# A change to a kernel

A Trainium2 kernel in Tile. Each change is traced through the code before it is run; then its result is given, and at the end why.

## The inputs

From the reference program:

~~~python
D_MODEL = 1024
BATCH = 1
SEQ = 1024
DEPTH = 2
N_META = 16
N_EVEN = (DEPTH + 1) // 2
N_ODD = DEPTH // 2
LRU_WIDTH = D_MODEL // 2
LRU_HEADS = 4
LRU_HEAD_DIM = LRU_WIDTH // LRU_HEADS
CONV_WIDTH = 4
LRU_C = 8.0
MLA_HEADS = 8
MLA_NOPE = 64
MLA_ROPE = 32
MLA_V = 64
MLA_Q_RANK = D_MODEL // 4
MLA_KV_RANK = D_MODEL // 8
ATTN_BLOCK = 128
EVEN_IN = 2 * LRU_WIDTH + MLA_Q_RANK + MLA_KV_RANK + MLA_ROPE
EVEN_MIX = LRU_WIDTH + MLA_HEADS * MLA_V
RET_HEADS = 4
RET_QK_DIM = D_MODEL // RET_HEADS
RET_V_DIM = 2 * RET_QK_DIM
RET_CHUNK = 128
RET_IN = 2 * RET_HEADS * RET_QK_DIM + 2 * RET_HEADS * RET_V_DIM
RET_MIX = RET_HEADS * RET_V_DIM
D_FF = 4 * D_MODEL
ROPE_BASE = 10000.0
DN_ALPHA = (2 * DEPTH) ** 0.25
DN_BETA = (8 * DEPTH) ** -0.25
EPS = 1e-5
NEG_INF = -1e30
kernel_name = 'hybrid_rglru_mla_retention_deepnorm'
_drawn_inputs = setup_inputs
def setup_inputs(seed: int = 0) -> dict:
    key = jax.random.key(seed)
    ks = iter(jax.random.split(key, 40))
    f32 = jnp.float32
    def nrm(shape, scale):
        return jax.random.normal(next(ks), shape, f32) * scale
    u = jax.random.uniform(next(ks), (N_EVEN, LRU_WIDTH), f32, minval=0.9, maxval=0.999)
    a_base = u ** (1.0 / LRU_C)
    lru_lambda = jnp.log(a_base) - jnp.log1p(-a_base)
    return {
        'x': nrm((BATCH, SEQ, D_MODEL), 1.0),
        'meta_tokens': nrm((N_META, D_MODEL), 1.0),
        'ev_w_in': nrm((N_EVEN, D_MODEL, EVEN_IN), D_MODEL ** -0.5),
        'ev_conv_w': nrm((N_EVEN, CONV_WIDTH, LRU_WIDTH), CONV_WIDTH ** -0.5),
        'ev_conv_b': nrm((N_EVEN, LRU_WIDTH), 0.02),
        'ev_w_rg_a': nrm((N_EVEN, LRU_HEADS, LRU_HEAD_DIM, LRU_HEAD_DIM), LRU_HEAD_DIM ** -0.5),
        'ev_b_rg_a': nrm((N_EVEN, LRU_WIDTH), 0.02),
        'ev_w_rg_x': nrm((N_EVEN, LRU_HEADS, LRU_HEAD_DIM, LRU_HEAD_DIM), LRU_HEAD_DIM ** -0.5),
        'ev_b_rg_x': nrm((N_EVEN, LRU_WIDTH), 0.02),
        'ev_lru_lambda': lru_lambda,
        'ev_q_norm_g': 1.0 + nrm((N_EVEN, MLA_Q_RANK), 0.02),
        'ev_w_uq': nrm((N_EVEN, MLA_Q_RANK, MLA_HEADS * (MLA_NOPE + MLA_ROPE)), MLA_Q_RANK ** -0.5),
        'ev_kv_norm_g': 1.0 + nrm((N_EVEN, MLA_KV_RANK), 0.02),
        'ev_w_ukv': nrm((N_EVEN, MLA_KV_RANK, MLA_HEADS * (MLA_NOPE + MLA_V)), MLA_KV_RANK ** -0.5),
        'ev_w_out': nrm((N_EVEN, EVEN_MIX, D_MODEL), DN_BETA * EVEN_MIX ** -0.5),
        'od_w_in': nrm((N_ODD, D_MODEL, RET_IN), D_MODEL ** -0.5),
        'od_w_out': nrm((N_ODD, RET_MIX, D_MODEL), DN_BETA * RET_MIX ** -0.5),
        'ln_mix_g': 1.0 + nrm((DEPTH, D_MODEL), 0.02),
        'ln_mix_b': nrm((DEPTH, D_MODEL), 0.02),
        'mlp_w1': nrm((DEPTH, D_MODEL, D_FF), D_MODEL ** -0.5),
        'mlp_w2': nrm((DEPTH, D_FF, D_MODEL), DN_BETA * D_FF ** -0.5),
        'ln_mlp_g': 1.0 + nrm((DEPTH, D_MODEL), 0.02),
        'ln_mlp_b': nrm((DEPTH, D_MODEL), 0.02),
    }
def setup_inputs(seed=0):
    import zlib
    import numpy as np
    out = dict(_drawn_inputs(seed))
    spreads = {}
    factors = {'ev_conv_b': 23.232,
     'ev_b_rg_a': 200.0,
     'ev_b_rg_x': 200.0,
     'ev_q_norm_g': 8.0,
     'ev_kv_norm_g': 8.0,
     'ev_w_rg_a': 30.456,
     'ev_lru_lambda': 23.488,
     'ev_conv_w': 8.0,
     'ev_w_rg_x': 8.0}
    for name, (base, spread) in spreads.items():
        noise = np.random.default_rng([zlib.crc32(name.encode()), seed]).standard_normal(out[name].shape)
        drawn = base * np.exp(spread * noise) if base else spread * noise
        out[name] = __import__('jax').numpy.asarray(drawn.astype(out[name].dtype))
    for name, factor in factors.items():
        out[name] = (out[name] * factor).astype(out[name].dtype)
    return out
~~~

## The kernel

This version passes the check below. Parts that the changes do not touch are left out, as marked.

~~~python
import math
from collections import deque
import numpy as np
import concourse.bass as bass
import concourse.tile as tile
from concourse import mybir
F32 = mybir.dt.float32
F32R = mybir.dt.float32r
AF = mybir.ActivationFunctionType
ALU = mybir.AluOpType
AX = mybir.AxisListType
P = 128
D = 1024
KT = D // P
META = 16
SEQ = 1024
T = META + SEQ
LRU = 512
HEADS = 8
RET = 4
FF = 4096
NB = FF // 512
ALPHA = 4.0 ** 0.25
EPS = 1e-5
SCALE = 96.0 ** -0.5
SLOT = T
NSLOT = 50
SPANS = [(0, 348), (348, 694), (694, 1040)]
HALVES = [(0, 512), (512, 1024)]
CHUNKS = [(0, 272), (272, 528), (528, 784), (784, 1040)]
CHUNKS_X = [(0, 256), (256, 512), (512, 768), (768, 1024)]
ATOK = [(128 * i, min(128 * i + 128, T)) for i in range(9)]
PARAMS = [
    ("cw", 16), ("cb", 4), ("ba", 4), ("bx", 4), ("lam", 4), ("qg", 2), ("kg", 1),
    ("g00", 8), ("b00", 8), ("g01", 8), ("b01", 8), ("g10", 8), ("b10", 8), ("g11", 8), ("b11", 8),
]
CONSTS = [("ident", 128), ("ones", 128), ("amask", 128), ("rmask", 128), ("ks", 36), ("eps", 1)]
def _offsets(fields):
    at, out = 0, {}
    for name, n in fields:
        out[name] = (at, n)
        at += n
    return out, at
def _mtiles(w):
    k, m = w.shape
    return np.ascontiguousarray(
        w.reshape(k // P, P, m // P, P).transpose(2, 1, 0, 3).reshape(m // P, P, k))
def _cols(v):
    return v.reshape(-1, P).T
def _rope_tables(half):
    inv = (10000.0 ** (-np.arange(half, dtype=np.float32) / np.float32(half)).astype(np.float64)).astype(np.float32)
    ang = (np.arange(T, dtype=np.float32)[:, None] * inv[None, :]).astype(np.float64)
    return np.cos(ang).astype(np.float32).T, np.sin(ang).astype(np.float32).T
def _shape_constants():
    out = {}
    c = np.zeros((P, _offsets(CONSTS)[1]), np.float32)
    off = _offsets(CONSTS)[0]
    def put(name, v):
        a, n = off[name]
        c[:, a:a + n] = v
    idx = np.arange(P)
    put("ident", np.eye(P, dtype=np.float32))
    put("ones", 1.0 / D)
    put("amask", np.where(idx[None, :] <= idx[:, None], 0.0, -1e30))
    put("rmask", np.where(idx[None, :] >= idx[:, None], 1.0, 0.0))
    put("eps", EPS)
    lg = np.log((1.0 - 2.0 ** (-5.0 - np.arange(RET))).astype(np.float32)).astype(np.float64)
    ks = np.zeros((P, RET, 9))
    for j, (a, b) in enumerate(ATOK):
        ks[:b - a, :, j] = np.exp(-lg[None, :] * np.arange(a, b)[:, None]) / 16.0
    put("ks", ks.reshape(P, 36))
    out["consts"] = c
    co, si = _rope_tables(16)
    out["rope32"] = np.stack([np.tile(np.concatenate([co, co]), (4, 1)),
                              np.tile(np.concatenate([-si, si]), (4, 1))])
    co, si = _rope_tables(128)
    out["ropek"] = np.stack([co, si])
    g = np.exp(lg[:, None] * np.arange(META, T)[None, :])
    q = np.stack([co[:, META:], si[:, META:]]).astype(np.float64)
    out["ropeq"] = (q[None] * g[:, None, None, :]).astype(np.float32)
    return {k: np.ascontiguousarray(v, np.float32) for k, v in out.items()}
def _lay_out(inp):
    a = {}
    h = np.concatenate([inp["meta_tokens"], inp["x"][0]], axis=0)
    a["xT"] = h.reshape(T, KT, P).transpose(1, 2, 0)
    w = inp["ev_w_in"][0]
    a["win"] = _mtiles(w[:, :1408])
# ... lines 88 to 111 left out
    p = [_cols(inp["ev_conv_w"][0][j]) for j in range(4)]
    p += [_cols(inp[n][0]) for n in ("ev_conv_b", "ev_b_rg_a", "ev_b_rg_x", "ev_lru_lambda", "ev_q_norm_g", "ev_kv_norm_g")]
    for l in range(2):
        p += [_cols(inp[n][l]) for n in ("ln_mix_g", "ln_mix_b", "ln_mlp_g", "ln_mlp_b")]
    a["params"] = np.concatenate(p, axis=1)
    return {k: np.ascontiguousarray(v) for k, v in a.items()}
class _Slot:
    def __init__(self, t, i):
        self.t, self.i = t, i
    def __getitem__(self, key):
        return self.t[key]
    @property
    def f(self):
        return self.t.bitcast(F32)
class _Trunk:
    def __init__(self, tc, d, out, scratch, spill):
        self.tc, self.nc, self.d, self.out, self.scratch, self.spill = tc, tc.nc, d, out, scratch, spill
        self.n = 0
    def run(self):
        tc = self.tc
        with tc.tile_pool(name="const", bufs=1) as cp, tc.tile_pool(name="slots", bufs=1) as sp, \
                tc.tile_pool(name="psum", bufs=1, space=bass.MemoryType.PSUM) as pp:
            self.cp, self.sp, self.pp = cp, sp, pp
            self.free = deque(range(NSLOT))
            self.rr = {}
            self.plan()
            self.constants()
            x = self.load_x()
            y, acc = self.even_mixer(x)
            x, acc = self.mlp(0, y, acc, T, SPANS, CHUNKS, keep=False)
            x, acc = self.odd_mixer(x)
            self.mlp(1, x, acc, SEQ, HALVES, CHUNKS_X, keep=False, last=True)
    def name(self, s):
        self.n += 1
        return f"{s}_{self.n}"
    def slot(self, dt=F32, shape=(P, SLOT), rows=P):
        i = self.free.popleft()
        return _Slot(self.sp.tile(list(shape), dt, name=self.name("s"), tag=f"u{i}"), i)
    def drop(self, *slots):
        for s in slots:
            self.free.append(s.i)
    def bank(self, cls):
        i = self.rr.get(cls, 0)
        self.rr[cls] = i + 1
        tag = {"a": ("s0", "s1"), "b": ("s2", "s3"), "t": ("t0", "t1"),
               "all": ("s0", "s1", "s2", "s3")}[cls]
        tag = tag[i % len(tag)]
        shape = [P, 2, 512] if tag[0] == "t" else [P, 512]
        return self.pp.tile(shape, F32, name=self.name("p"), tag=tag)
    def plan(self):
        d = self.d
        u = []
        u += [d["win"][m] for m in (8, 9, 10)] + [d["wkpe"]]
        u += [d["win"][m] for m in (4, 5, 6, 7, 0)] + [d["wrg"]]
        u += [d["win"][m] for m in (1, 2, 3)] + [d["wuqp"], d["wuqn"], d["wukv"]]
        u += [d["wout0"][m] for m in range(8)]
        def mlp(l):
            w1 = [[d[f"w1_{l}"][4 * b + i] for i in range(4)] for b in range(NB)]
            w2 = [[d[f"w2_{l}"][4 * b + i] for i in range(4)] for b in range(NB)]
            o = list(w1[0])
            for b in range(NB):
                if b + 1 < NB:
                    o += w1[b + 1]
                o += w2[b]
            return o
        u += mlp(0)
        for h in range(RET):
            u += [d["wv1"][4 * h + i] for i in range(4)]
            u += [d["wk1"][2 * h + i] for i in range(2)]
            u += [d["wq1"][2 * h + i] for i in range(2)]
            u += [d["wg1"][4 * h + i] for i in range(4)]
        u += [d["wo1a"][m] for m in range(8)]
        u += [d["wo1b"][m] for m in range(8)]
        u += mlp(1)
        self.units = u
        self.raw, self.ready = {}, {}
        self.n_raw = self.n_ready = self.n_used = 0
    def _load(self):
        i = self.n_raw
        src = self.units[i]
        s = self.slot(F32, (P, 1024))
        n = src.shape[-1]
        self.nc.sync.dma_start(s[:, :n], src)
        self.raw[i] = (s, n)
        self.n_raw += 1
    def _split(self):
        i = self.n_ready
        s, n = self.raw.pop(i)
        hi, lo = self.slot(F32R, (P, 1024)), self.slot(F32R, (P, 1024))
        self.round(hi[:, :n], s[:, :n])
        self.nc.vector.tensor_sub(lo[:, :n], s[:, :n], hi.f[:, :n])
        self.drop(s)
        self.ready[i] = (hi, lo)
        self.n_ready += 1
    def round(self, out, in_):
        self.nc.scalar.copy(out, in_)
    def ahead(self, reserve, splits=3, raws=2):
        end = len(self.units)
        while self.n_ready < min(end, self.n_used + splits):
            need = 2 + (1 if self.n_raw <= self.n_ready else 0)
            if len(self.free) < need + reserve:
                break
            if self.n_raw <= self.n_ready:
                self._load()
            self._split()
        while self.n_raw < min(end, self.n_ready + raws) and len(self.free) > reserve:
            self._load()
    def weight(self, reserve=4, splits=2, raws=2):
        i = self.n_used
        if self.n_raw <= i:
            self._load()
        if self.n_ready <= i:
            self._split()
        self.n_used += 1
        self.ahead(reserve, splits, raws)
        return self.ready.pop(i)
    def mm3(self, ps, pairs):
        n = len(pairs)
        for i, ((wh, wl), (xh, xl)) in enumerate(pairs):
            self.nc.tensor.matmul(ps, wh, xh, start=(i == 0), stop=False)
            self.nc.tensor.matmul(ps, wh, xl, start=False, stop=False)
            self.nc.tensor.matmul(ps, wl, xh, start=False, stop=(i == n - 1))
    def gemm(self, ps, w, x, lo, hi, kts=None, k0=0):
        kts = range(len(x)) if kts is None else kts
        self.mm3(ps, [((w[0][:, (k0 + k) * P:(k0 + k + 1) * P], w[1][:, (k0 + k) * P:(k0 + k + 1) * P]),
                       (x[k][0][:, lo:hi], x[k][1][:, lo:hi])) for k in kts])
    def split(self, src, hi, lo, hif, lo_eng=None):
        self.round(hi, src)
        (lo_eng or self.nc.vector).tensor_sub(lo, src, hif)
    def constants(self):
        nc, d = self.nc, self.d
        for key, fields in (("params", PARAMS), ("consts", CONSTS)):
            off, n = _offsets(fields)
            t = self.cp.tile([P, n], F32, name=key)
            nc.gpsimd.dma_start(t, d[key])
            for name, (a, w) in off.items():
                setattr(self, name, t[:, a:a + w])
    def load_x(self):
# ... lines 250 to 252 left out
        for k in range(KT):
            raw, hi, lo = self.slot(), self.slot(F32R), self.slot(F32R)
            (nc.sync if k % 2 else nc.scalar).dma_start(raw[:, :], self.d["xT"][k])
            if k == 1:
                self._split()
            if k % 2 == 0:
                nc.gpsimd.tensor_scalar(hi[:, :], raw[:, :], 1.0, 0.0, ALU.mult, ALU.add)
            else:
                nc.scalar.copy(hi[:, :], raw[:, :])
            nc.vector.tensor_sub(lo[:, :], raw[:, :], hi.f)
            self.drop(raw)
            x.append((hi, lo))
        return x
    def rstd(self, ps, scale, y, t, v):
        nc = self.nc
        nc.scalar.activation(y, ps, AF.Abs_reciprocal_sqrt, scale=scale, bias=self.eps)
        nc.vector.tensor_scalar(v, ps, -0.5 * scale, -0.5 * EPS, ALU.mult, ALU.add)
        nc.vector.tensor_mul(t, y, y)
        nc.vector.tensor_mul(t, t, v)
        nc.vector.scalar_tensor_tensor(y, t, 1.5, y, ALU.add, ALU.mult)
        return y
    def layer_norm(self, acc, lo, hi, g, b, x, keep, out=None):
        nc = self.nc
        w = hi - lo
        cols = slice(lo, hi)
        tmp, tmp2 = self.slot(), self.slot()
        s1 = tmp[:, 0:w]
        nc.gpsimd.tensor_add(s1, acc[0][:, cols], acc[1][:, cols])
        for m in range(2, KT):
            nc.gpsimd.tensor_add(s1, s1, acc[m][:, cols])
        st = self.bank("t")
        mean, var = st[:, 0, :w], st[:, 1, :w]
        nc.tensor.matmul(mean, self.ones, s1, start=True, stop=True)
        q = [tmp2[:, 0:w], tmp2[:, 272:272 + w], tmp2[:, 544:544 + w], tmp[:, 272:272 + w]]
        for m in range(KT):
            nc.vector.tensor_sub(acc[m][:, cols], acc[m][:, cols], mean)
        for m in range(4):
            nc.scalar.activation(q[m], acc[m][:, cols], AF.Square)
# ... lines 291 to 312 left out
    def rows_of(self, x, func=AF.Copy, reserve=6):
        nc = self.nc
        w = self.weight(reserve=reserve)
        t = self.slot()
        for lo, hi in SPANS:
            ps = self.bank("all")[:, :hi - lo]
            self.gemm(ps, w, x, lo, hi)
            nc.scalar.activation(t[:, lo:hi], ps, func)
        self.drop(*w)
        return t
    def rope_tables(self):
        cs, sn = self.slot(), self.slot()
        self.nc.sync.dma_start(cs[:, :], self.d["rope32"][0])
        self.nc.sync.dma_start(sn[:, :], self.d["rope32"][1])
        return cs, sn
    def even_mixer(self, x):
# ... lines 329 to 333 left out
        kp, kph, kpl = self.slot(), self.slot(F32R), self.slot(F32R)
        for lo, hi in SPANS:
# ... lines 336 to 346 left out
        kn = self.latents(lat[2:], self.kg, 8.0)
        conv, split = [], []
        for m in range(4):
# ... lines 350 to 355 left out
            self.drop(src)
            conv.append(c)
        gate = [self.rows_of(x, AF.Gelu_apprx_tanh, 4)]
        wr = self.weight(reserve=4)
        rs, xs = [], []
        for m in range(4):
# ... lines 362 to 365 left out
            for lo, hi in SPANS:
                for j, (t, b) in enumerate(((r, self.ba), (i, self.bx))):
                    ps = self.bank("all")[:, :hi - lo]
                    self.gemm(ps, wr, [(ch, cl)], lo, hi, k0=2 * m + j)
                    nc.scalar.activation(t[:, lo:hi], ps, AF.Sigmoid, bias=b[:, m:m + 1])
            self.drop(ch, cl)
            nc.gpsimd.tensor_mul(i[:, :], i[:, :], c[:, :])
            self.drop(c)
            rs.append(r)
            xs.append(i)
        self.drop(*wr)
        gate += [self.rows_of(x, AF.Gelu_apprx_tanh, 1) for _ in range(3)]
# ... lines 378 to 381 left out
        for m in range(4):
            a = self.slot()
            nc.scalar.activation(a[:, :], rs[m][:, :], AF.Exp, scale=sp8n[:, m:m + 1])
            nc.scalar.activation(rs[m][:, :], rs[m][:, :], AF.Tanh, scale=sp8[:, m:m + 1])
            av.append(a)
        for m in range(4):
            r, a, i = rs[m], av[m], xs[m]
# ... lines 389 to 393 left out
            nc.vector.tensor_tensor_scan(u[:, :], a[:, :], i[:, :], 0.0, ALU.mult, ALU.add)
            nc.gpsimd.tensor_mul(gate[m][:, :], gate[m][:, :], u[:, :])
            nc.sync.dma_start(self.spill[m], gate[m][:, :])
            self.drop(u, r, a, i, gate[m])
        y = self.attention(q, kn[0], kph, kpl)
        self.ahead(reserve=20)
        out = []
        for m in range(4):
            t = self.slot()
            nc.sync.dma_start(t[:, :], self.spill[m])
            h, l = self.slot(F32R), self.slot(F32R)
            self.split(t[:, :], h[:, :], l[:, :], h.f)
            self.drop(t)
            out.append((h, l))
        return self.out_proj(out + y)
    def softplus8(self):
        nc = self.nc
        t = self.cp.tile([P, 28], F32, name="sp")
        e, s, q, r, m, a, b = (t[:, 4 * i:4 * i + 4] for i in range(7))
        nc.scalar.activation(e, self.lam, AF.Abs)
        nc.scalar.activation(e, e, AF.Exp, scale=-1.0)
        nc.vector.tensor_scalar(s, e, 2.0, None, ALU.add)
        nc.vector.reciprocal(s, s)
        nc.vector.tensor_mul(s, s, e)
        nc.vector.tensor_mul(q, s, s)
        nc.vector.memset(r, 1.0 / 17)
        for n in (15, 13, 11, 9, 7, 5, 3, 1):
            nc.vector.tensor_mul(r, r, q)
            nc.vector.tensor_scalar(r, r, 1.0 / n, None, ALU.add)
        nc.vector.tensor_mul(r, r, s)
        nc.vector.tensor_scalar(m, self.lam, -1.0, 0.0, ALU.mult, ALU.max)
        nc.vector.tensor_scalar(r, r, 2.0, None, ALU.mult)
        nc.vector.tensor_add(m, m, r)
        nc.vector.tensor_scalar(a, m, 8.0, None, ALU.mult)
        nc.vector.tensor_scalar(b, m, -8.0, None, ALU.mult)
        return a, b
    def latents(self, lat, g, scale):
# ... lines 431 to 437 left out
        for lo, hi in SPANS:
            ps = self.bank("all")[:, :hi - lo]
            nc.tensor.matmul(ps, self.ones, s[:, lo:hi], start=True, stop=True)
            r = self.rstd(ps, scale, u[:, 0:hi - lo], u[:, 348:348 + hi - lo], s[:, lo:hi])
            for i, t in enumerate(lat):
                nc.vector.scalar_tensor_tensor(t[:, lo:hi], t[:, lo:hi], g[:, i:i + 1], r, ALU.mult, ALU.mult)
                h, l = out[i]
# ... lines 445 to 447 left out
    def queries(self, qn):
# ... lines 449 to 452 left out
        for j in range(2):
            f, h, l = self.slot(), self.slot(F32R), self.slot(F32R)
            for lo, hi in SPANS:
                t = self.bank("t")
                for n in range(2):
                    ps = t[:, n, :hi - lo]
# ... lines 459 to 462 left out
            nc.vector.tensor_add(f[:, :], f[:, :], h.f)
            nc.scalar.copy(h[:, :], f[:, :])
            nc.vector.tensor_sub(l[:, :], f[:, :], h.f)
            self.drop(f)
            pe.append((h, l))
        self.drop(*w, cs, sn)
        w = self.weight(reserve=12, splits=1, raws=0)
        q = []
        for g in range(4):
            ab = [(self.slot(F32R), self.slot(F32R)) for _ in range(2)]
            for lo, hi in SPANS:
                ps = self.bank("all")[:, :hi - lo]
                self.mm3(ps, [((w[0][:, 512 * k + 128 * g:][:, :P], w[1][:, 512 * k + 128 * g:][:, :P]),
                               (qn[k][0][:, lo:hi], qn[k][1][:, lo:hi])) for k in range(2)])
                self.nope(ps, ab, lo, hi)
            for e in range(2):
                j = (2 * g + e) % 4
                for n in range(2):
                    nc.gpsimd.dma_start(ab[e][n][64:96, :], pe[g // 2][n][32 * j:32 * j + 32, :])
            q += ab
        self.drop(*w)
        for t in pe + qn:
            self.drop(*t)
        return q
    def keys(self, kn, w, g, kph, kpl):
        ab = [(self.slot(F32R), self.slot(F32R)) for _ in range(2)]
        for e in range(2):
            for n, t in enumerate((kph, kpl)):
                self.nc.gpsimd.dma_start(ab[e][n][64:96, :], t[64:96, :])
        for lo, hi in SPANS:
            ps = self.bank("a")[:, :hi - lo]
            self.mm3(ps, [((w[0][:, 128 * g:128 * g + P], w[1][:, 128 * g:128 * g + P]),
                           (kn[0][:, lo:hi], kn[1][:, lo:hi]))])
            self.nope(ps, ab, lo, hi)
        return ab
    def attention(self, q, kn, kph, kpl):
        w = self.weight(reserve=50)
        ks, vs, y, todo = {}, {}, [], []
        ks[0] = self.keys(kn, w, 0, kph, kpl)
        vs[0] = self.values(kn, w, 0)
        for g in range(4):
            down, up = list(range(8, -1, -1)), list(range(9))
            for a, b in zip(down, up):
                todo += [(g, 0, a), (g, 1, b)]
        n = len(todo)
        p, pt, ops, left = {}, {}, {}, {}
        for g in range(4):
            for e in range(2):
                left[g, e] = [4, 4, 1]
        for t in range(-3, n):
            if 0 <= t + 3 < n:
                g, e, i = todo[t + 3]
                if g % 2 == 0 and g // 2 not in vs:
                    vs[g // 2] = self.values(kn, w, g // 2)
                if g not in ks:
                    ks[g] = self.keys(kn, w, g, kph, kpl)
                p[t + 3] = self.softmax(q[2 * g + e], ks[g][e], i)
            if 0 <= t + 1 < n:
                g, e, i = todo[t + 1]
                pt[t + 1] = self.turn(p.pop(t + 1), i)
            if t < 0:
                continue
            g, e, i = todo[t]
            if e == 0 and i == 8:
                y.append((self.slot(F32R), self.slot(F32R)))
            c = i // 4
            if (g, e, c) not in ops:
                ops[g, e, c] = self.bank("b")
            self.weigh(ops[g, e, c], pt.pop(t), vs[g // 2], (2 * g + e) % 4, i)
            left[g, e][c] -= 1
            if left[g, e][c] == 0:
                self.gather(ops.pop((g, e, c)), c, e, *y[g])
            if t % 18 == 17:
                for s in q[2 * g:2 * g + 2] + ks.pop(g):
                    self.drop(*s)
                if g % 2 == 1:
                    self.drop(*vs[g // 2])
        self.drop(*w, *kn, kph, kpl)
        return y
    def nope(self, ps, ab, lo, hi):
        nc = self.nc
        for e, rows in enumerate((slice(0, 64), slice(64, 128))):
            h, l = ab[e]
            nc.scalar.copy(h[0:64, lo:hi], ps[rows])
            nc.vector.tensor_sub(l[0:64, lo:hi], ps[rows], h.f[0:64, lo:hi])
    def values(self, kn, w, half):
        nc = self.nc
        v = [self.slot(F32R, (P, 4, 256)) for _ in range(5)]
        for i, (lo, hi) in enumerate(ATOK):
            n = hi - lo
            ps = self.bank("b")[:n, :256]
            c = slice(512 + 256 * half, 768 + 256 * half)
            self.mm3(ps, [((kn[0][:, lo:hi], kn[1][:, lo:hi]), (w[0][:, c], w[1][:, c]))])
            a, al = self.vtile(v, i)
            nc.scalar.copy(a[:n], ps)
            nc.vector.tensor_sub(al[:n], ps, a.bitcast(F32)[:n])
        return v
    def vtile(self, v, i):
        if i == 8:
            return v[4][:, 0, :], v[4][:, 1, :]
        return v[i // 4][:, i % 4, :], v[2 + i // 4][:, i % 4, :]
    def softmax(self, q, k, i):
        nc = self.nc
        rows = slice(0, 96)
        qa, nk = ATOK[i]
        r = nk - qa
        t = self.bank("t")
        if nk <= 512:
            parts = [(t[:r, 0, :nk], 0, nk)]
            views = [(t[:r, 0, :nk], 0, nk)]
        elif nk <= 1024:
            h = nk // 2
            parts = [(t[:r, 0, :h], 0, h), (t[:r, 1, :h], h, nk)]
            views = [(t[:r, :, :h], 0, nk)]
        else:
            e = self.bank("a")
            parts = [(t[:r, 0, :], 0, 512), (t[:r, 1, :], 512, 1024), (e[:r, :nk - 1024], 1024, nk)]
            views = [(t[:r, :, :], 0, 1024), (e[:r, :nk - 1024], 1024, nk)]
        for ps, a, b in parts:
            self.mm3(ps, [((q[0][rows, qa:nk], q[1][rows, qa:nk]), (k[0][rows, a:b], k[1][rows, a:b]))])
        ps, a, b = parts[-1]
        dg = ps[:, qa - a:nk - a]
        nc.vector.tensor_add(dg, dg, self.amask[:r, :r])
        p = self.slot()
        st = self.slot_small()
        mx, nb, ls, ri = (st[:r, n:n + 1] for n in range(4))
        for n, (vw, a, b) in enumerate(views):
            o = mx if n == 0 else nb
            nc.vector.reduce_max(o, vw, axis=AX.XY if len(vw.shape) == 3 else AX.X)
        if len(views) == 2:
            nc.vector.tensor_max(mx, mx, nb)
        nc.vector.tensor_scalar(nb, mx, -SCALE, None, ALU.mult)
        for n, (vw, a, b) in enumerate(views):
            o = p[:r, a:b]
            if len(vw.shape) == 3:
                o = o.rearrange("p (h n) -> p h n", h=2)
            nc.scalar.activation(o, vw, AF.Exp, scale=SCALE, bias=nb, accum_out=ls if n == 0 else mx)
        if len(views) == 2:
            nc.vector.tensor_add(ls, ls, mx)
        nc.vector.reciprocal(ri, ls)
        nc.gpsimd.tensor_scalar(p[:r, :nk], p[:r, :nk], ri, 1.0, ALU.mult, ALU.mult)
        return p
    def turn(self, p, i):
        nc = self.nc
        r = ATOK[i][1] - ATOK[i][0]
        kts = ATOK[:i + 1]
        out = []
        for c in range(0, len(kts), 4):
            grp = kts[c:c + 4]
            tp = self.bank("a").rearrange("p (j n) -> p j n", j=4)
            pt = self.slot(F32R, (P, 2, 4, 128))
            for j, (a, b) in enumerate(grp):
                nc.tensor.transpose(tp[:b - a, j, :r], p[:r, a:b], self.ident[:r, :r])
            n, m = grp[0][1] - grp[0][0], len(grp)
            nc.scalar.copy(pt[:n, 0, :m, :r], tp[:n, :m, :r])
            nc.vector.tensor_sub(pt[:n, 1, :m, :r], tp[:n, :m, :r], pt.f[:n, 0, :m, :r])
            out.append(pt)
        self.drop(p)
        return out
    def weigh(self, ops, pts, v, hv, i):
        nc = self.nc
        r = ATOK[i][1] - ATOK[i][0]
        oc = ops[:64, 128 * (i % 4):128 * (i % 4) + r]
        cc = slice(64 * hv, 64 * hv + 64)
        for j, (a, b) in enumerate(ATOK[:i + 1]):
            n = b - a
            vh, vl = self.vtile(v, j)
            pt = pts[j // 4]
            ph, pl = pt[:n, 0, j % 4, :r], pt[:n, 1, j % 4, :r]
            nc.tensor.matmul(oc, vh[:n, cc], ph, start=(j == 0), stop=False)
            nc.tensor.matmul(oc, vh[:n, cc], pl, start=False, stop=False)
            nc.tensor.matmul(oc, vl[:n, cc], ph, start=False, stop=(j == i))
        self.drop(*pts)
    def gather(self, ops, c, odd, yh, yl):
        nc = self.nc
        rows = slice(64, 128) if odd else slice(0, 64)
        a = 512 * c
        b = min(a + 512, T)
        nc.scalar.copy(yh[rows, a:b], ops[:64, :b - a])
        nc.vector.tensor_sub(yl[rows, a:b], ops[:64, :b - a], yh.f[rows, a:b])
    def slot_small(self):
        i = self.rr.get("small", 0)
        self.rr["small"] = i + 1
        return self.cp.tile([P, 4], F32, name=self.name("st"), tag=f"st{i % 6}")
    def out_proj(self, y):
        nc = self.nc
        acc = [self.slot() for _ in range(KT)]
        for m in range(KT):
            nc.gpsimd.dma_start(acc[m][:, :], self.d["xT"][m])
        ws = [self.weight(reserve=6, splits=8 - m) for m in range(KT)]
        for lo, hi in CHUNKS:
            for m in range(KT):
                ps = self.bank("b")[:, :hi - lo]
                self.gemm(ps, ws[m], y, lo, hi)
                nc.vector.scalar_tensor_tensor(acc[m][:, lo:hi], acc[m][:, lo:hi], ALPHA, ps, ALU.mult, ALU.add)
            if hi == T:
                for w in ws:
                    self.drop(*w)
            self.layer_norm(acc, lo, hi, self.g00, self.b00, y, True)
        return y, acc
    def mlp(self, l, x, acc, tt, spans, chunks, keep, last=False):
        nc = self.nc
        g, b_ = (self.g01, self.b01) if l == 0 else (self.g11, self.b11)
        def up(ps, r, h, lo, hi):
            nc.scalar.activation(r[:, lo:hi], ps, AF.Relu)
            nc.vector.tensor_mul(r[:, lo:hi], r[:, lo:hi], r[:, lo:hi])
            nc.scalar.copy(h[0][:, lo:hi], r[:, lo:hi])
            nc.vector.tensor_sub(h[1][:, lo:hi], r[:, lo:hi], h[0].f[:, lo:hi])
        def first_block(n):
            ws = [self.weight(reserve=4, splits=n - i) for i in range(n)]
            hs = [(self.slot(F32R), self.slot(F32R)) for _ in range(n)]
            rs = [self.slot() for _ in range(n)]
            for lo, hi in chunks:
                for i in range(n):
                    ps = self.bank("a")[:, :hi - lo]
                    self.gemm(ps, ws[i], x, lo, hi)
                    up(ps, rs[i], hs[i], lo, hi)
            for i in range(n):
                self.drop(*ws[i], rs[i])
            return hs
        def up_block(b):
            hs = first_block(3) if b == 0 else []
            for m in range(len(hs), 4):
                w = self.weight(reserve=3)
                h, r = (self.slot(F32R), self.slot(F32R)), self.slot()
                for lo, hi in spans:
                    ps = self.bank("a")[:, :hi - lo]
                    self.gemm(ps, w, x, lo, hi)
                    up(ps, r, h, lo, hi)
                self.drop(*w, r)
                hs.append(h)
            return hs
        def down(ps, m, lo, hi):
            nc.vector.tensor_add(acc[m][:, lo:hi], acc[m][:, lo:hi], ps)
        h = up_block(0)
        for b in range(NB):
            nxt = up_block(b + 1) if b + 1 < NB else None
            if b + 1 < NB:
                for m in range(0, KT, 2):
                    w = self.weight(reserve=3)
                    for j in range(2):
                        for lo, hi in spans:
                            ps = self.bank("b")[:, :hi - lo]
                            self.gemm(ps, w, h, lo, hi, k0=4 * j)
                            down(ps, m + j, lo, hi)
                    self.drop(*w)
            else:
                ws = [self.weight(reserve=4, splits=6 - m) for m in range(4)]
                for lo, hi in chunks:
                    for m in range(KT):
                        ps = self.bank("b")[:, :hi - lo]
                        self.gemm(ps, ws[m // 2], h, lo, hi, k0=4 * (m % 2))
                        down(ps, m, lo, hi)
                    if hi == tt:
                        for t in ws + h:
                            self.drop(*t)
                    self.layer_norm(acc, lo, hi, g, b_, x, keep, self.out if last else None)
            if b + 1 < NB:
                for t in h:
                    self.drop(*t)
            h = nxt
        if keep:
            return x, acc
        self.drop(*acc)
        return x, None
    def odd_mixer(self, x):
        nc, d = self.nc, self.d
        ck, sk = self.slot(), self.slot()
        nc.sync.dma_start(ck[:, :], d["ropek"][0])
        nc.sync.dma_start(sk[:, :], d["ropek"][1])
        kept = None
        for h in range(RET):
            v = self.ret_values(x)
            k = self.ret_rope(x, SPANS, 0, T, ck, sk)
            cq, sq = self.slot(F32, (P, SEQ)), self.slot(F32, (P, SEQ))
            nc.sync.dma_start(cq[:, :], d["ropeq"][h, 0])
            nc.sync.dma_start(sq[:, :], d["ropeq"][h, 1])
            q = self.ret_rope(x, HALVES, META, SEQ, cq, sq)
            self.drop(cq, sq)
# ... lines 742 to 748 left out
            for m in range(4):
                w = self.weight(reserve=6)
                sg = self.slot(F32, (P, SEQ))
                yh, yl = self.slot(F32R, (P, SEQ)), self.slot(F32R, (P, SEQ))
                for lo, hi in HALVES:
                    ps = self.bank("b")[:, :hi - lo]
                    self.gemm(ps, w, x, META + lo, META + hi)
                    nc.scalar.activation(sg[:, lo:hi], ps, AF.Silu)
                    nc.vector.tensor_mul(sg[:, lo:hi], sg[:, lo:hi], o[m][:, lo:hi])
                    self.split(sg[:, lo:hi], yh[:, lo:hi], yl[:, lo:hi], yh.f[:, lo:hi])
                self.drop(*w, sg, o[m])
                if h < RET - 1:
                    for n, t in enumerate((yh, yl)):
                        nc.gpsimd.dma_start(self.scratch[4 * h + m, n], t[:, :])
                    self.drop(yh, yl)
                else:
                    ys.append((yh, yl))
        acc = []
        for k in range(KT):
            a = self.slot(F32, (P, SEQ))
            xh, xl = x[k]
            nc.vector.tensor_add(a[:, :], xh.f[:, META:], xl.f[:, META:])
            nc.vector.tensor_scalar(a[:, :], a[:, :], ALPHA, None, ALU.mult)
            self.drop(xh, xl)
            acc.append(a)
        y = ys + self.reload(0)
        late = self.reload(1) + self.reload(2)
        for m in range(KT):
            w = self.weight(reserve=2)
            for lo, hi in HALVES:
                ps = self.bank("a")[:, :hi - lo]
                self.gemm(ps, w, y, lo, hi)
                nc.vector.tensor_add(acc[m][:, lo:hi], acc[m][:, lo:hi], ps)
            self.drop(*w)
        for t in y:
            self.drop(*t)
        ws = [self.weight(reserve=6, splits=8 - m) for m in range(KT)]
        for lo, hi in CHUNKS_X:
# ... lines 787 to 795 left out
    def reload(self, h):
        out = []
        for m in range(4):
            t = (self.slot(F32R, (P, SEQ)), self.slot(F32R, (P, SEQ)))
            for n in range(2):
                self.nc.gpsimd.dma_start(t[n][:, :], self.scratch[4 * h + m, n])
            out.append(t)
        return out
# ... lines 804 to 807 left out
        for i, (lo, hi) in enumerate(ATOK):
# ... lines 809 to 818 left out
    def rtile(self, v, i):
        if i == 8:
            return v[8][:, 0, :], v[8][:, 1, :]
        return v[i // 2][:, i % 2, :], v[4 + i // 2][:, i % 2, :]
# ... lines 823 to 826 left out
        for lo, hi in spans:
# ... lines 828 to 845 left out
    def retain(self, h, q, k, v):
        nc = self.nc
        o = [self.slot(F32, (P, SEQ)) for _ in range(4)]
        for half in range(2):
# ... lines 850 to 852 left out
            tiles = [(a, min(b, end)) for a, b in ATOK if a < end]
            def scores(j):
                a, b = tiles[j]
                r = b - a
                at = a - META - base
                lo = max(0, at)
                n = 512 - lo
                ps = self.bank("a")[:r, :n]
                self.mm3(ps, [((k[e][0][:, a:b], k[e][1][:, a:b]),
                               (q[e][0][:, base + lo:base + 512], q[e][1][:, base + lo:base + 512])) for e in range(2)])
                s = self.slot(F32R, (P, 2, 512))
                ks = self.ks[:r, 9 * h + j:9 * h + j + 1]
                m0 = lo - at
                d0 = max(0, r - m0)
                if d0:
                    f = self.slot(F32, (P, 128))
                    nc.vector.scalar_tensor_tensor(f[:r, :d0], ps[:, :d0], ks, self.rmask[:r, m0:r], ALU.mult, ALU.mult)
                    self.split(f[:r, :d0], s[:r, 0, :d0], s[:r, 1, :d0], s.f[:r, 0, :d0])
                    self.drop(f)
                if d0 < n:
                    nc.scalar.activation(s[:r, 0, d0:n], ps[:, d0:], AF.Copy, scale=ks)
                    nc.vector.scalar_tensor_tensor(s[:r, 1, d0:n], ps[:, d0:], ks, s.f[:r, 0, d0:n], ALU.mult, ALU.subtract)
                return s, r, lo, n
# ... lines 876 to 902 left out
        ps = self.bank("t")
        for lo, hi in HALVES:
# ... lines 905 to 911 left out
def _build(nc, arrays):
    d = {}
    for name, a in arrays.items():
        d[name] = nc.dram_tensor(f"in_{name}", a.shape, F32, kind="ExternalInput").ap()
    out = nc.dram_tensor("out_0", (KT, P, SEQ), F32, kind="ExternalOutput").ap()
    scratch = nc.dram_tensor("y_scratch", (12, 2, P, SEQ), F32R, kind="Internal").ap()
    spill = nc.dram_tensor("r_scratch", (4, P, T), F32, kind="Internal").ap()
    with tile.TileContext(nc) as tc:
        _Trunk(tc, d, out, scratch, spill).run()
def kernel(**inputs):
    import concourse.bacc as bacc
    from concourse.bass_utils import run_bass_kernel_spmd
    arrays = _lay_out({k: np.asarray(v) for k, v in inputs.items()})
    arrays.update(_shape_constants())
    nc = bacc.Bacc("TRN2", target_bir_lowering=False, num_devices=1)
    _build(nc, arrays)
    r = run_bass_kernel_spmd(nc, [{f"in_{k}": v for k, v in arrays.items()}], core_ids=[0])
    y = r.results[0]["out_0"]
    return np.ascontiguousarray(y.transpose(2, 0, 1)).reshape(1, SEQ, D)
~~~

## The check

Each version is built for the chip and then run in the instruction-level simulator with its race detector on. The run must end, and the outputs must be finite and agree with the reference within bounds. A version can fail by a data race, a semaphore race, a deadlock, NaN or inf, wrong values, a read of memory that it has not written, or a refusal by the build. The simulator fills memory that was never written with NaN and refuses most reads of bytes that still belong to an earlier tile. Tile gives a tile its slot at its first write; tiles of one tag take their slots in the order in which the code first writes them, while other ready work may be reordered; a deadlock over slots is found when the kernel is built.

## Change 1, to the kernel above

~~~diff
--- before.py
+++ after.py
@@ -29,6 +29,9 @@
 HALVES = [(0, 512), (512, 1024)]
 CHUNKS = [(0, 272), (272, 528), (528, 784), (784, 1040)]
 CHUNKS_X = [(0, 256), (256, 512), (512, 768), (768, 1024)]
+LEAD = 4
+QT = 116
+QTOK = [(QT * i, min(QT * i + QT, T)) for i in range(9)]
 ATOK = [(128 * i, min(128 * i + 128, T)) for i in range(9)]
 PARAMS = [
     ("cw", 16), ("cb", 4), ("ba", 4), ("bx", 4), ("lam", 4), ("qg", 2), ("kg", 1),
@@ -154,7 +157,7 @@
         i = self.rr.get(cls, 0)
         self.rr[cls] = i + 1
         tag = {"a": ("s0", "s1"), "b": ("s2", "s3"), "t": ("t0", "t1"),
-               "all": ("s0", "s1", "s2", "s3")}[cls]
+               "all": ("s0", "s1", "s2", "s3"), "r": ("s0", "s1"), "c": ("s2",), "o": ("s3",)}[cls]
         tag = tag[i % len(tag)]
         shape = [P, 2, 512] if tag[0] == "t" else [P, 512]
         return self.pp.tile(shape, F32, name=self.name("p"), tag=tag)
@@ -484,60 +487,65 @@
         for t in pe + qn:
             self.drop(*t)
         return q
-    def keys(self, kn, w, g, kph, kpl):
+    def key_tiles(self, kph, kpl):
         ab = [(self.slot(F32R), self.slot(F32R)) for _ in range(2)]
         for e in range(2):
             for n, t in enumerate((kph, kpl)):
                 self.nc.gpsimd.dma_start(ab[e][n][64:96, :], t[64:96, :])
+        return ab
+    def keys(self, kn, w, g, ab):
         for lo, hi in SPANS:
-            ps = self.bank("a")[:, :hi - lo]
+            ps = self.bank("r")[:, :hi - lo]
             self.mm3(ps, [((w[0][:, 128 * g:128 * g + P], w[1][:, 128 * g:128 * g + P]),
                            (kn[0][:, lo:hi], kn[1][:, lo:hi]))])
             self.nope(ps, ab, lo, hi)
         return ab
     def attention(self, q, kn, kph, kpl):
         w = self.weight(reserve=50)
+        kb = [self.key_tiles(kph, kpl) for _ in range(2)]
+        self.drop(kph, kpl)
         ks, vs, y, todo = {}, {}, [], []
-        ks[0] = self.keys(kn, w, 0, kph, kpl)
+        ks[0] = self.keys(kn, w, 0, kb[0])
         vs[0] = self.values(kn, w, 0)
         for g in range(4):
-            down, up = list(range(8, -1, -1)), list(range(9))
-            for a, b in zip(down, up):
-                todo += [(g, 0, a), (g, 1, b)]
+            for a in range(9):
+                todo += [(g, 0, 8 - a), (g, 1, a)]
         n = len(todo)
-        p, pt, ops, left = {}, {}, {}, {}
-        for g in range(4):
-            for e in range(2):
-                left[g, e] = [4, 4, 1]
-        for t in range(-3, n):
-            if 0 <= t + 3 < n:
-                g, e, i = todo[t + 3]
-                if g % 2 == 0 and g // 2 not in vs:
+        sc, p, pt, acc = {}, {}, {}, None
+        L = LEAD
+        for t in range(-L, n):
+            if 0 <= t + L < n:
+                g, e, i = todo[t + L]
+                if g not in ks:
+                    ks[g] = self.keys(kn, w, g, kb[g % 2])
+                if g // 2 not in vs:
                     vs[g // 2] = self.values(kn, w, g // 2)
-                if g not in ks:
-                    ks[g] = self.keys(kn, w, g, kph, kpl)
-                p[t + 3] = self.softmax(q[2 * g + e], ks[g][e], i)
+                sc = self.scores(q[2 * g + e], ks[g][e], i)
             if 0 <= t + 1 < n:
-                g, e, i = todo[t + 1]
-                pt[t + 1] = self.turn(p.pop(t + 1), i)
+                pt[t + 1] = self.turn(p.pop(t + 1), todo[t + 1][2])
+            if 0 <= t + L < n:
+                p[t + L] = self.softmax(sc, todo[t + L][2])
             if t < 0:
                 continue
             g, e, i = todo[t]
-            if e == 0 and i == 8:
+            if t % 18 == 0:
                 y.append((self.slot(F32R), self.slot(F32R)))
-            c = i // 4
-            if (g, e, c) not in ops:
-                ops[g, e, c] = self.bank("b")
-            self.weigh(ops[g, e, c], pt.pop(t), vs[g // 2], (2 * g + e) % 4, i)
-            left[g, e][c] -= 1
-            if left[g, e][c] == 0:
-                self.gather(ops.pop((g, e, c)), c, e, *y[g])
+                acc = self.bank("o")
+            r = QTOK[i][1] - QTOK[i][0]
+            oc = acc[:64, 256 * e + 128 * (t // 2 % 2):][:, :r]
+            self.weigh(oc, pt.pop(t), vs[g // 2], (2 * g + e) % 4, i)
+            self.gather(oc, i, e, *y[g])
             if t % 18 == 17:
-                for s in q[2 * g:2 * g + 2] + ks.pop(g):
+                for s in q[2 * g:2 * g + 2]:
                     self.drop(*s)
+                if g == 2:
+                    for s in ks[1]:
+                        self.drop(*s)
                 if g % 2 == 1:
                     self.drop(*vs[g // 2])
-        self.drop(*w, *kn, kph, kpl)
+        for s in ks[2]:
+            self.drop(*s)
+        self.drop(*w, *kn)
         return y
     def nope(self, ps, ab, lo, hi):
         nc = self.nc
@@ -548,9 +556,9 @@
     def values(self, kn, w, half):
         nc = self.nc
         v = [self.slot(F32R, (P, 4, 256)) for _ in range(5)]
-        for i, (lo, hi) in enumerate(ATOK):
+        for i, (lo, hi) in enumerate(QTOK):
             n = hi - lo
-            ps = self.bank("b")[:n, :256]
+            ps = self.bank("r")[:n, :256]
             c = slice(512 + 256 * half, 768 + 256 * half)
             self.mm3(ps, [((kn[0][:, lo:hi], kn[1][:, lo:hi]), (w[0][:, c], w[1][:, c]))])
             a, al = self.vtile(v, i)
@@ -561,25 +569,32 @@
         if i == 8:
             return v[4][:, 0, :], v[4][:, 1, :]
         return v[i // 4][:, i % 4, :], v[2 + i // 4][:, i % 4, :]
-    def softmax(self, q, k, i):
-        nc = self.nc
+    def scores(self, q, k, i):
         rows = slice(0, 96)
-        qa, nk = ATOK[i]
+        qa, nk = QTOK[i]
         r = nk - qa
-        t = self.bank("t")
         if nk <= 512:
-            parts = [(t[:r, 0, :nk], 0, nk)]
-            views = [(t[:r, 0, :nk], 0, nk)]
+            t = self.bank("c")
+            parts = views = [(t[:r, :nk], 0, nk)]
         elif nk <= 1024:
+            t = self.bank("t")
             h = nk // 2
             parts = [(t[:r, 0, :h], 0, h), (t[:r, 1, :h], h, nk)]
             views = [(t[:r, :, :h], 0, nk)]
         else:
-            e = self.bank("a")
-            parts = [(t[:r, 0, :], 0, 512), (t[:r, 1, :], 512, 1024), (e[:r, :nk - 1024], 1024, nk)]
-            views = [(t[:r, :, :], 0, 1024), (e[:r, :nk - 1024], 1024, nk)]
+            t = self.bank("t")
+            e = self.bank("c")
+            h = qa // 2
+            parts = [(t[:r, 0, :h], 0, h), (t[:r, 1, :h], h, qa), (e[:r, :r], qa, nk)]
+            views = [(t[:r, :, :h], 0, qa), (e[:r, :r], qa, nk)]
         for ps, a, b in parts:
             self.mm3(ps, [((q[0][rows, qa:nk], q[1][rows, qa:nk]), (k[0][rows, a:b], k[1][rows, a:b]))])
+        return parts, views
+    def softmax(self, sc, i):
+        nc = self.nc
+        parts, views = sc
+        qa, nk = QTOK[i]
+        r = nk - qa
         ps, a, b = parts[-1]
         dg = ps[:, qa - a:nk - a]
         nc.vector.tensor_add(dg, dg, self.amask[:r, :r])
@@ -604,42 +619,47 @@
         return p
     def turn(self, p, i):
         nc = self.nc
-        r = ATOK[i][1] - ATOK[i][0]
-        kts = ATOK[:i + 1]
+        r = QTOK[i][1] - QTOK[i][0]
+        kts = QTOK[:i + 1]
         out = []
-        for c in range(0, len(kts), 4):
-            grp = kts[c:c + 4]
-            tp = self.bank("a").rearrange("p (j n) -> p j n", j=4)
+        g = -(-len(kts) // (-(-len(kts) // 4)))
+        for c in range(0, len(kts), g):
+            grp = kts[c:c + g]
+            tp = self.bank("r").rearrange("p (j n) -> p j n", j=4)
             pt = self.slot(F32R, (P, 2, 4, 128))
             for j, (a, b) in enumerate(grp):
                 nc.tensor.transpose(tp[:b - a, j, :r], p[:r, a:b], self.ident[:r, :r])
+                out.append((pt, j))
             n, m = grp[0][1] - grp[0][0], len(grp)
-            nc.scalar.copy(pt[:n, 0, :m, :r], tp[:n, :m, :r])
-            nc.vector.tensor_sub(pt[:n, 1, :m, :r], tp[:n, :m, :r], pt.f[:n, 0, :m, :r])
-            out.append(pt)
+            full = [j for j, (a, b) in enumerate(grp) if b - a == n]
+            for j0, j1, n in [(0, len(full), n)] + [(j, j + 1, b - a) for j, (a, b) in enumerate(grp) if b - a < n]:
+                nc.scalar.copy(pt[:n, 0, j0:j1, :r], tp[:n, j0:j1, :r])
+                nc.vector.tensor_sub(pt[:n, 1, j0:j1, :r], tp[:n, j0:j1, :r], pt.f[:n, 0, j0:j1, :r])
         self.drop(p)
         return out
-    def weigh(self, ops, pts, v, hv, i):
-        nc = self.nc
-        r = ATOK[i][1] - ATOK[i][0]
-        oc = ops[:64, 128 * (i % 4):128 * (i % 4) + r]
+    def weigh(self, oc, pts, v, hv, i):
+        nc = self.nc
+        r = QTOK[i][1] - QTOK[i][0]
         cc = slice(64 * hv, 64 * hv + 64)
-        for j, (a, b) in enumerate(ATOK[:i + 1]):
+        for j, (a, b) in enumerate(QTOK[:i + 1]):
             n = b - a
             vh, vl = self.vtile(v, j)
-            pt = pts[j // 4]
-            ph, pl = pt[:n, 0, j % 4, :r], pt[:n, 1, j % 4, :r]
+            pt, s = pts[j]
+            ph, pl = pt[:n, 0, s, :r], pt[:n, 1, s, :r]
             nc.tensor.matmul(oc, vh[:n, cc], ph, start=(j == 0), stop=False)
             nc.tensor.matmul(oc, vh[:n, cc], pl, start=False, stop=False)
             nc.tensor.matmul(oc, vl[:n, cc], ph, start=False, stop=(j == i))
-        self.drop(*pts)
-    def gather(self, ops, c, odd, yh, yl):
+        done = []
+        for pt, _ in pts:
+            if pt not in done:
+                done.append(pt)
+        self.drop(*done)
+    def gather(self, oc, i, odd, yh, yl):
         nc = self.nc
         rows = slice(64, 128) if odd else slice(0, 64)
-        a = 512 * c
-        b = min(a + 512, T)
-        nc.scalar.copy(yh[rows, a:b], ops[:64, :b - a])
-        nc.vector.tensor_sub(yl[rows, a:b], ops[:64, :b - a], yh.f[rows, a:b])
+        a, b = QTOK[i]
+        nc.scalar.copy(yh[rows, a:b], oc)
+        nc.vector.tensor_sub(yl[rows, a:b], oc, yh.f[rows, a:b])
     def slot_small(self):
         i = self.rr.get("small", 0)
         self.rr["small"] = i + 1
~~~

### Trace

1. The diff, in order.
- Constants: `LEAD = 4` and `QTOK`, nine tiles of 116 tokens, the last being 928..1040 (112 tokens).
- `bank`: classes "r" (s0, s1), "c" (s2), "o" (s3), on existing tags.
- `keys` is divided: `key_tiles` allocates four slots and fills rows 64:96; `keys` rewrites rows 0:64 of a given set.
- `attention`: two key sets `kb`, early drop of `kph, kpl`, lead of 4, one "o" bank per g, new drops.
- `values`: `QTOK` tiles, bank "r".
- `softmax` is divided into `scores` (banks "t" and "c") and `softmax`.
- `turn`: balanced groups, `out` holds (pt, j) pairs, the short tile is copied separately.
- `weigh` and `gather`: one tile at a time, with output region `oc`.

2. Shapes of `scores`. i=0 gives nk=116 and i=3 gives 464, both in "c". i=4 gives nk=580, h=290, and the diagonal starts at 464-290=174 in the second part, ending at 290. i=7 gives h=464. i=8 gives h=464, two parts covering 0..928, and a third `e[:r, :r]` of 112 columns. No part exceeds 512 fp32, so each matmul stays in one bank, as the Trainium skill's PSUM page requires. The views cover just the written columns.

3. Could `turn` read unwritten rows at the short tile? For i=8 there are 9 tiles, g=3, and the last group is tiles 6, 7, 8. `full` is [0, 1] with n=116; j=2 is copied with n=112. Every copied row was transposed, and `weigh` reads `pt[:n, 0, s, :r]` with the same n. For i=4, g=3 gives groups of 3 and 2. Group size never exceeds 4, so the four 128-column places suffice. Closed by `[(j, j + 1, b - a) for j, (a, b) in enumerate(grp) if b - a < n]`.

4. Could sharing bank s3 among 18 outputs spoil an accumulation? The offset is `256 * e + 128 * (t // 2 % 2)`: t=0..4 gives 0, 256, 128, 384, 0. The furthest end is 384+116=500. The skill's PSUM page says a first matmul clears written-bits over the whole bank in its quadrants, but not data. Each `weigh` finishes its chain before the next begins on TensorE, where matmuls complete in program order, so no open group loses its bits. PE against the `gather` reads is one tensor and one bank, which Tile serializes.

5. PSUM slot order. "c" is first written in `scores(t+4)`, and its last reader is `softmax(t+4)`; only `turn`, on "r", stands between. "o" changes at t=18, 36, 54, after the previous g's last `gather`. In code order every bank's last use precedes its next first write, so the banks alone make no cycle.

6. Key sets. `kb` is two sets of four slots, and `keys` ends with `return ab`, so ks[0] and ks[2] are kb[0], while ks[1] and ks[3] are kb[1]. `keys` for g=2 is emitted at t=32, after g=0's last scores (t=13); for g=3 at t=50, after g=1's last scores (t=31). Rewriting rows 0:64 is a dependence inside one tile, which Tile tracks. Rows 64:96 persist, and the drop of `kph, kpl` follows the DMAs that read them in code order. The reuse itself holds.

7. When are the sets dropped? At t=53, `if g == 2: for s in ks[1]: self.drop(*s)` frees kb[1]. ks[3] is that same list, made at t=50. By t=53 only scores 54..57 of g=3 are emitted; scores 58..71 are emitted at t=54..67 and still read kb[1]. kb[0], finished with after g=2, is held until the end by `for s in ks[2]`. Is the early release harmless because the free deque is long?

8. Count at the end of t=53. Live: q for g=3, 4; y, 6; vs[1], 5; kn, 2; w, 2; kb[0], 4; p[55..57], 3; pt[54] (i=8), 3. That is 29, leaving 21 free; kb[1]'s four were appended last, so 17 stand before them. Any weight held ahead lessens that number. The lines of `queries` that could decide this are left out, but they could only bring the reuse sooner.

9. Pops after that, in order turn, softmax, y:
- t=54: turn(55) 1, p[58] 1, y 2; total 4.
- t=55: turn(56), i=7, 2, p[59] 1; total 7.
- t=56: turn(57) 1, p[60] 1; total 9.
- t=57: turn(58), i=6, 2, p[61] 1; total 12.
- t=58: turn(59) 1, p[62] 1; total 14.
- t=59: turn(60), i=5, 2, p[63] 1; total 17.
- t=60: turn(61) takes the 18th slot, the first of kb[1], and p[64] takes the second.

Slots dropped meanwhile are appended behind kb[1]. A miscount of a few would move the collision by an iteration or two, still well before t=67.

10. Follow t=60. The new tile p[64] has the tag of a kb[1] tile. Tile's release of the old tile depends on all its accessors, including scores up to 71. So the first write of p[64], the Exp in `softmax(64)`, waits for scores 65..71. todo[64] is (3, 0, 3), in bank s2. todo[66] is (3, 0, 2), also s2, so scores 66 needs that bank released, which needs the Exp of `softmax(64)` to have read it. Exp 64 waits for the kb[1] release, that waits for scores 66, and scores 66 waits for Exp 64: a cycle. Reordering ready work does not break it, because tiles of tag s2 are first written in code order.

11. Could slots run out earlier, as an empty deque? Around t=32: q 12, kn 2, w 2, kb 8, vs 10, y 4, making 38, with 3 p and up to 6 pt (at t=35). That is about 47 of 50, and a stray weight or two fits. At g=0 the total is 16+2+2+8+5+2=35 plus the same few. No exhaustion follows from the printed lines.

12. `self.drop(*done)` removes each pt once, since `_Slot` compares by identity. `gather` writes columns `QTOK[i]`, and the nine i for both e cover 0..1040. Nothing further is found there.

13. Weighing: the shapes, the short tile and the bank sharing close. The one fault is the drop of ks[1] at g == 2 while ks[3] is the same storage. It leads to a circular wait between the reused key slot and bank s2, independent of timing. Since the reuse waits for release, stale or overwritten data is less likely than a deadlock found while the kernel is built. The forecast is a deadlock.

Verdict before the run: it deadlocks (chance of passing: 4 in 100).

### Result

The version deadlocked.

~~~text
DeadlockException: Deadlock detected!
Tile s_784_5185 (needed by I-5193, InstDMACopy from kernel.py::671) is waiting for a slot of tag 'u25' of pool 'slots' (bufs=1); all of that tag's slots are held by s_221_1684.
Tile s_785_5186 (needed by I-5194, InstDMACopy from kernel.py::671) is waiting for a slot of tag 'u26' of pool 'slots' (bufs=1); all of that tag's slots are held by s_222_1685.
Tile s_786_5187 (needed by I-5195, InstDMACopy from kernel.py::671) is waiting for a slot of tag 'u24' of pool 'slots' (bufs=1); all of that tag's slots are held by s_223_1686.
Tile s_787_5188 (needed by I-5196, InstDMACopy from kernel.py::671) is waiting for a slot of tag 'u46' of pool 'slots' (bufs=1); all of that tag's slots are held by s_224_1687.
Tile s_788_5189 (needed by I-5197, InstDMACopy from kernel.py::671) is waiting for a slot of tag 'u44' of pool 'slots' (bufs=1); all of that tag's slots are held by s_493_3374.
Tile s_789_5190 (needed by I-5198, InstDMACopy from kernel.py::671) is waiting for a slot of tag 'u47' of pool 'slots' (bufs=1); all of that tag's slots are held by s_494_3375.
Tile s_801_5221 (needed by I-5223, InstTensorCopy from kernel.py::210) is waiting for a slot of tag 'u39' of pool 'slots' (bufs=1); all of that tag's slots are held by s_179_1370.
Tile s_2086_17976 (needed by I-17977, InstDMACopy from kernel.py::197) is waiting for a slot of tag 'u45' of pool 'slots' (bufs=1); all of that tag's slots are held by s_665_4459.
Tile s_697_4673 (needed by I-4677, InstActivation from kernel.py::614) is waiting for a slot of tag 'u15' of pool 'slots' (bufs=1); all of that tag's slots are held by s_240_1777.
Tile s_701_4696 (needed by I-4701, InstTensorCopy from kernel.py::636) is waiting for a slot of tag 'u18' of pool 'slots' (bufs=1); all of that tag's slots are held by s_241_1778.
Tile s_702_4704 (needed by I-4708, InstActivation from kernel.py::614) is waiting for a slot of tag 'u21' of pool 'slots' (bufs=1); all of that tag's slots are held by s_242_1779.
[cut]
~~~

## Trying a fix

Steps 7 and 10 found it. The first attention entry, `s_697_4673`, an Exp waiting on `u15` held by `s_240_1777`, is likely a key tile dropped early; `s_701_4696` and `s_702_4704` behind `s_241_1778` and `s_242_1779` match. The rest look downstream; the message is cut.

~~~diff
--- before.py
+++ after.py
@@ -539,11 +539,9 @@
                 for s in q[2 * g:2 * g + 2]:
                     self.drop(*s)
-                if g == 2:
-                    for s in ks[1]:
+                if g >= 2:
+                    for s in ks[g]:
                         self.drop(*s)
                 if g % 2 == 1:
                     self.drop(*vs[g // 2])
-        for s in ks[2]:
-            self.drop(*s)
         self.drop(*w, *kn)
         return y
~~~

After the last scores of g=2 at t=49, `kb[0]` has no reader, so its drop at t=53 is safe; `kb[1]` now lasts until t=71, past its last scores at t=67. Each set is dropped once, and four slots are freed at both points as before, so the number of free slots never falls. The order of slot reuse changes, and a fault in values could have been hidden, but the printed shapes and bank orders close. Chance of passing: 90 in 100.

The patched version passed the check.

The run confirms that dropping `kb[0]` at t=53 and `kb[1]` at t=71 removes the deadlock, though the patched version was not run on a chip. It does not test either of the two edits in its one hunk alone. The patch cures the fault, adds no order and gives up no part of the change. In the forecast, "the number of free slots never falls" is false: each allocation lowers it; only the four slots freed at each point are unchanged.

## Why change 1 failed

A tag's slot waits for all accessors of its old tile, those later than the drop in code order included. A reader after the drop is therefore safe only if it does not itself wait, through any tile or bank, on the first write of the tile that takes the slot next. That rule comes from the slot allocation of the code and Tile's releases, not from the chip. Before the change each g took fresh key slots and dropped exactly those with `ks.pop(g)` after its last use, so no later entry named them.

On a chip. The build stops while the instructions are being ordered, so no program exists and nothing reaches a chip.

The trace in hindsight. Step 7 decided it, and the result settles its question: the early drop is not harmless.

Steps 9 and 10 each have a false claim. In step 9, "turn(61) takes the 18th slot, the first of kb[1], and p[64] takes the second": by the printed names p[63] likely takes the first, turn(61) the second and p[64] the third, so 16 slots stood before them, not step 8's "17 stand before them". One raw weight held ahead would explain it; step 8 allowed for that, and its lines are left out.

In step 10, "waits for scores 65..71": each `kb[1]` tile serves one e, so on that reading p[64]'s slot waits only for 65, 67, 69 and 71, and not directly for scores 66. The cycle still closes through 71, which follows 66 on s2.

Step 11's doubt about an empty deque is settled: the ordering failed, not the count. The patched version frees four slots at about the same two points and passes.

To carry over. When per-group tiles become sets reused by index parity, list for every drop which later dictionary entries name the same tiles, and check whether any use of them is emitted after the drop. If one is, either move the drop behind it or show that the use does not wait on the first write of the tile that takes the slot.
